# A change to a kernel

A Trainium2 kernel in raw Bass. Each change is traced through the code before it is run; then its result is given, and at the end why.

## The inputs

From the reference program:

~~~python
D_MODEL = 1024
BATCH = 1
SEQ = 1024
DEPTH = 1
MEM_LEN = 256
HEAD_DIM = 64
EPS = 1e-6
N_LRU_HEADS = 6
D_LRU = N_LRU_HEADS * HEAD_DIM
CONV_WIDTH = 4
LRU_C = 8.0
N_SWA_HEADS = 6
N_SWA_KV = 2
SWA_GROUP = N_SWA_HEADS // N_SWA_KV
D_SWA = N_SWA_HEADS * HEAD_DIM
D_SWA_KV = N_SWA_KV * HEAD_DIM
WINDOW = 128
BLOCK = 128
N_MEM_HEADS = 4
D_MEM = N_MEM_HEADS * HEAD_DIM
D_MIX = D_LRU + D_SWA + D_MEM
D_IN = 2 * D_LRU + D_SWA + 2 * D_SWA_KV + D_MEM
N_EXPERTS = 32
TOP_K = 4
D_FF = D_MODEL
SWIGLU_ALPHA = 1.702
SWIGLU_LIMIT = 7.0
MOE_BLOCK = 128
kernel_name = "hymba_style_rglru_swa_sink_mem_moe"
_drawn_inputs = setup_inputs
def setup_inputs(seed: int = 0) -> dict:
    key = jax.random.key(seed)
    ks = jax.random.split(key, 32)
    f32 = jnp.float32
    L = DEPTH
    def nrm(k, shape, scale):
        return jax.random.normal(k, shape, f32) * scale
    def gain(k, shape):
        return 1.0 + 0.05 * jax.random.normal(k, shape, f32)
    u = jax.random.uniform(ks[8], (L, D_LRU), f32, 0.9, 0.999)
    a0 = u ** (1.0 / LRU_C)
    lam = jnp.log(a0) - jnp.log1p(-a0)
    return {
        "x": jax.random.normal(ks[0], (BATCH, SEQ, D_MODEL), f32),
        "mem": jax.random.normal(ks[1], (BATCH, MEM_LEN, D_MODEL), f32),
        "g_mix": gain(ks[2], (L, D_MODEL)),
        "w_in": nrm(ks[3], (L, D_MODEL, D_IN), D_MODEL ** -0.5),
        "conv_w": nrm(ks[4], (L, CONV_WIDTH, D_LRU), CONV_WIDTH ** -0.5),
        "conv_b": nrm(ks[5], (L, D_LRU), 0.02),
        "lru_wa": nrm(ks[6], (L, N_LRU_HEADS, HEAD_DIM, HEAD_DIM), HEAD_DIM ** -0.5),
        "lru_ba": nrm(ks[7], (L, D_LRU), 0.02),
        "lru_wx": nrm(ks[9], (L, N_LRU_HEADS, HEAD_DIM, HEAD_DIM), HEAD_DIM ** -0.5),
        "lru_bx": nrm(ks[10], (L, D_LRU), 0.02),
        "lru_lambda": lam,
        "q_norm_swa": gain(ks[11], (L, HEAD_DIM)),
        "k_norm_swa": gain(ks[12], (L, HEAD_DIM)),
        "swa_sinks": nrm(ks[13], (L, N_SWA_HEADS), 0.5),
        "g_mem": gain(ks[14], (L, D_MODEL)),
        "w_mem_kv": nrm(ks[15], (L, D_MODEL, 2 * D_MEM), D_MODEL ** -0.5),
        "q_norm_mem": gain(ks[16], (L, HEAD_DIM)),
        "k_norm_mem": gain(ks[17], (L, HEAD_DIM)),
        "g_out_lru": gain(ks[18], (L, D_LRU)),
        "g_out_swa": gain(ks[19], (L, D_SWA)),
        "g_out_mem": gain(ks[20], (L, D_MEM)),
        "w_out": nrm(ks[21], (L, D_MIX, D_MODEL), D_MIX ** -0.5),
        "g_ffn": gain(ks[22], (L, D_MODEL)),
        "w_router": nrm(ks[23], (L, D_MODEL, N_EXPERTS), D_MODEL ** -0.5),
        "b_router": nrm(ks[24], (L, N_EXPERTS), 0.01),
        "w1": nrm(ks[25], (L, N_EXPERTS, D_MODEL, 2 * D_FF), D_MODEL ** -0.5),
        "b1": nrm(ks[26], (L, N_EXPERTS, 2 * D_FF), 0.02),
        "w2": nrm(ks[27], (L, N_EXPERTS, D_FF, D_MODEL), D_FF ** -0.5),
        "b2": nrm(ks[28], (L, N_EXPERTS, D_MODEL), 0.02),
    }
def setup_inputs(seed=0):
    import zlib
    import numpy as np
    out = dict(_drawn_inputs(seed))
    spreads = {}
    factors = {'lru_ba': 6.807, 'lru_bx': 3.945, 'swa_sinks': 6.046, 'b1': 6.773, 'b2': 7.801}
    for name, (base, spread) in spreads.items():
        noise = np.random.default_rng([zlib.crc32(name.encode()), seed]).standard_normal(out[name].shape)
        drawn = base * np.exp(spread * noise) if base else spread * noise
        out[name] = __import__('jax').numpy.asarray(drawn.astype(out[name].dtype))
    for name, factor in factors.items():
        out[name] = (out[name] * factor).astype(out[name].dtype)
    return out
~~~

## The kernel

This version passes the check below. Parts that the changes do not touch are left out, as marked.

~~~python
from contextlib import ExitStack
import concourse.bass as bass
from concourse import mybir
F32 = mybir.dt.float32
F32R = mybir.dt.float32r
F16 = mybir.dt.float16
BF16 = mybir.dt.bfloat16
I32 = mybir.dt.int32
U32 = mybir.dt.uint32
ALU = mybir.AluOpType
ACT = mybir.ActivationFunctionType
AX_X = mybir.AxisListType.X
P = 128
D = 1024
S = 1024
NT = S // P
KD = D // P
# ... lines 18 to 21 left out
DL = 384
LT = DL // P
E = 32
TOPK = 4
FF = 1024
HALF = 512
# ... lines 28 to 31 left out
MAXPART = S // PASS
NPASS = 50
XW = D + E
SLOT = 2048
NSLOT = 12
NPART = 2 * NSLOT
# ... lines 38 to 44 stand in the diff
C_GMIX, C_GMEM, C_CONVW, C_CONVB, C_BA, C_BX, C_LAM, C_QS, C_KS, C_QM, C_KM, C_GOL, C_GOS, C_GOM = (
# ... lines 46 to 51 left out
def hymba_layer(nc, x, mem, g_mix, w_in, conv_w, conv_b, lru_wa, lru_ba, lru_wx, lru_bx, lru_lambda,
# ... lines 53 to 55 left out
    with ExitStack() as ctx:
        def sb(name, shape, dt=F32):
            return ctx.enter_context(nc.sbuf_tensor(name, shape, dt))
        def sem(name):
            return ctx.enter_context(nc.semaphore(name))
        ring = sb("ring", [P, RAW * SLOT])
# ... lines 62 to 78 left out
        TE, TPART, TTWO, TDBL, TALL = 0, P, 2 * P, 3 * P, 4 * P
# ... lines 80 to 89 left out
            return early.enter_context(nc.sbuf_tensor(name, shape, dt))
# ... lines 91 to 101 stand in the diff
        scores_sb = ring[:, 0:4608].rearrange("p (b h k) -> p b h k", b=3, h=NQ)
        probsT = ring[:, 4608:6144].rearrange("p (j q) -> p j q", j=12)
        o_sb = ring[:, 6144:6912].rearrange("p (b c) -> p b c", b=2)
        o_sq = ring[:, 11776:12160]
        xs = uT[:, 5:9, :]
        w_mem = uT[:, 9:13, :].rearrange("p a b -> p (a b)").rearrange("p (k c) -> p k c", k=KD)
# ... lines 108 to 140 left out
        b1_cols = km[:, :, :].rearrange("p a b -> p (a b)").rearrange("p (i e) -> p i e", e=E)
        early.close()
        w_hi = [sb(f"w_hi{i}", [P, 2, HALF], F32R) for i in range(SPLIT)]
        w_lo = [sb(f"w_lo{i}", [P, 2, HALF], F32R) for i in range(SPLIT)]
# ... lines 145 to 151 stand in the diff
        xT_hi, xT_lo = ([xT[:, g, w, :, :] for g in range(2)] for w in range(2))
        actT = sb("actT", [P, 2, 2, KD, P], F32R)
        actT_hi, actT_lo = ([actT[:, w, g, :, :] for g in range(2)] for w in range(2))
# ... lines 155 to 158 left out
        ps = ctx.enter_context(nc.psum_tensor("ps", [P, 8, HALF], F32))
        mem_in, w_mem_in, vec_in, rt_in, wout_in, kz_in, b2_in, gbc_in = map(
            sem, "mem_in w_mem_in vec_in rt_in wout_in kz_in b2_in gbc_in".split())
        x_in = [sem(f"x_in{i}") for i in range(2)]
        x_again = [sem(f"x_again{i}") for i in range(2)]
        scanned = sem("scanned")
        wA_in = [sem(f"wA_in{i}") for i in range(2)]
        wB_in = [sem(f"wB_in{i}") for i in range(3)]
        xrow_out = [sem(f"xrow_out{i}") for i in range(2)]
        gates_out, init_out = sem("gates_out"), sem("init_out")
# ... lines 169 to 177 left out
        in_done, in_out = sem("in_done"), sem("in_out")
# ... lines 179 to 181 left out
        gelu_done, ylru, lru_sq, lru_ss = sem("gelu_done"), sem("ylru"), sem("lru_sq"), sem("lru_ss")
        nsq, nss, nroot, normed = sem("nsq"), sem("nss"), sem("nroot"), sem("normed")
# ... lines 184 to 190 left out
        xt_done, xt_out, lg_done, lg_out = map(sem, "xt_done xt_out lg_done lg_out".split())
# ... lines 192 to 195 left out
        hi_ready = sem("hi_ready")
        raw_done = [sem(f"raw_done{i}") for i in range(RAW)]
        w_used, y_half = sem("w_used"), sem("y_half")
        b1_in, b1_zero, b1_plus, b1_hi, b1_lo, sel_ready, b1_turned = map(
            sem, "b1_in b1_zero b1_plus b1_hi b1_lo sel_ready b1_turned".split())
        onehot_ready, ids_done, idx_ready, idxcur_ready, gate_copied = map(
            sem, "onehot_ready ids_done idx_ready idxcur_ready gate_copied".split())
        xg_in = sem("xg_in")
        (scattered, h_free, gel_ready, act_ready, at_done,
         ahi_ready, alo_ready, combined, xgt_done, xhi_ready, xlo_ready) = (
            [sem(f"{n}{g}") for g in range(2)] for n in
            ("scattered h_free gel_ready act_ready at_done "
             "ahi_ready alo_ready combined xgt_done xhi_ready xlo_ready").split())
        vec_ps, vec_ready, lam_in, lam_exp, gw_in, rroot_ready, spread, lru_gained, kz_zero, padded = map(
            sem, "vec_ps vec_ready lam_in lam_exp gw_in rroot_ready spread lru_gained kz_zero padded".split())
        zeroed, moe_step = sem("zeroed"), sem("moe_step")
# ... lines 212 to 220 stand in the diff
        def score_banks(kind):
            return [(h, h + 1) for h in range(0, heads(kind), 2)]
        scb, hc, ytc = [0], [0], [0]
        for kind, _ in items:
# ... lines 225 to 228 left out
        for kind, _ in items:
            ptac.append(ptac[-1] + (heads(kind) // 2 + 1) // 2)
        def whole_of(groups):
            return WHOLE if len(groups) == 1 else ()
# ... lines 233 to 241 stand in the diff
            return ring[:, (h // 2 % RAW) * SLOT + (h % 2) * (SLOT // 2):(h // 2 % RAW) * SLOT + (h % 2 + 1) * (SLOT // 2)].rearrange(
                "p (k c) -> p k c", k=2)
        def pairs_apart(a):
            return a.rearrange("p k (c two) -> p k two c", two=2)
        def halves_of(a):
            return a.rearrange("p k (two c) -> p k two c", two=2)
        def slot(s):
            return ring[:, (s % RAW) * SLOT:(s % RAW + 1) * SLOT].rearrange("p (k c) -> p k c", k=4)
# ... lines 250 to 256 left out
        def load_vectors(eng, which):
            for base, k, at, n, src in vector_rows[which::2]:
                eng.dma_start(vrow[base:base + k, at:at + n], src).then_inc(vec_in, 16)
        block = ctx.enter_context(nc.Block())
        @block.sync
        def _(sp):
# ... lines 263 to 281 stand in the diff
                    sp.dma_start(kz[g][half][half * DH:(half + 1) * DH, :],
                                 uT[g * DH:(g + 1) * DH, K, :]).then_inc(kz_in, 16)
            sp.wait_ge(spread, len(norm_units))
# ... lines 285 to 290 stand in the diff
                if s < 8:
                    src = w1v[bass.ds(e, 1), :, 4 * (s % 2):4 * (s % 2) + 4, HALF * (s // 2):HALF * (s // 2) + HALF]
# ... lines 293 to 295 left out
                sp.dma_start(dst, src.rearrange("o p k c -> (o p) k c")).then_inc(slot_in[s % RAW], 16)
            sp.wait_ge(ylru, LT)
            sp.dma_start(gbc, g_ffn.to_broadcast([P, D])).then_inc(gbc_in, 16)
            sp.wait_ge(lru_ss, 1)
            sp.wait_ge(yt_out, ytc[-1])
# ... lines 301 to 324 left out
        def _(po):
# ... lines 326 to 363 left out
            po.affine_select(out=headrow[:, :, :], in_=headrow[:, :, :], compare_op=ALU.not_equal, fill=1.0, base=0,
# ... lines 365 to 371 stand in the diff
                u = uT[:, LRU + c, :]
                po.wait_ge(ylru, c + 1)
# ... lines 374 to 399 left out
            def gather_x():
                po.wait_ge(zeroed, 2)
                for g in range(2):
                    po.reg_add(last_row, none_reg, S - 1)
                    po.indirect_dma_start(out=xg[:, g, :], out_offset=None, in_=xrows[:, :],
                                          in_offset=by_index(idx_next, g),
# ... lines 406 to 411 stand in the diff
            total = po.value_load(ttab[0:1, TALL:TALL + 1], min_val=1, max_val=NPASS)
            with po.Fori(0, total) as p:
                two = po.value_load(ttab[0:1, bass.ds(p + TTWO, 1)], min_val=0, max_val=1)
# ... lines 415 to 438 left out
        def _(act_e):
# ... lines 440 to 460 left out
            for u in range(4):
                act_e.wait_ge(mkv_done, u + 1)
                dst = km[:, u, :] if u < 2 else vm[:, u - 2, :]
                act_e.activation(dst, ps[:, u, 0:MEM], ACT.Copy).then_inc(mkv_out, 1)
            def take_unit(i):
                h, c = units[i]
# ... lines 467 to 473 stand in the diff
                        act_e.wait_ge(gate_mm, 4 * c + 2 * g + h + 1)
                        if c and g == 0 and h == 0:
                            act_e.wait_ge(scanned, c)
# ... lines 477 to 483 left out
            def norm_square(n):
                t, w, g = normt[n]
                if n == 1:
                    act_e.wait_ge(mkv_out, 4)
                else:
                    act_e.wait_ge(in_out, upos[(1, (K, None, Q, Q + 1, Q + 2, QM, QM + 1)[n])] + 1)
                if n >= 2:
                    act_e.wait_ge(nss, n - 1)
                act_e.activation(sqtmp[:, n % 2, 0:w], t, ACT.Square).then_inc(nsq, 1)
            for i in range(8):
                take_unit(i)
# ... lines 495 to 518 stand in the diff
                act_e.wait_ge(nmx_ready, j + 1)
# ... lines 520 to 528 left out
            def take_probs(j):
                kind, b = items[j]
                for k in range(0, heads(kind) // 2, 2):
# ... lines 532 to 534 left out
                    act_e.activation(probsT[:, 4 * k:4 * k + 4, :], ps[:, 4, :].rearrange("p (a b) -> p a b", a=4),
                                     ACT.Copy).then_inc(pt_act, 1)
            def take_o(j):
# ... lines 538 to 542 left out
                act_e.activation(o_sq[:, 0:w], o_sb[:, j % 2, 0:w], ACT.Square,
# ... lines 544 to 549 stand in the diff
                    take_o(j - 1)
# ... lines 551 to 555 left out
            for i in range(NT):
# ... lines 557 to 562 left out
                for m in range(2):
# ... lines 564 to 566 left out
                    act_e.activation(xrT[i % 2][:, 4 * m:4 * m + 4, :],
                                     ps[:, 6, :].rearrange("p (a b) -> p a b", a=4), ACT.Copy).then_inc(xt_out, 1)
            act_e.wait_ge(ex_in, 1)
            act_e.activation(ex[:, :, :], ex[:, :, :], ACT.Exp).then_inc(ex_done, 1)
            for i in range(2):
                act_e.wait_ge(gt_done, 4 * i + 4)
                act_e.wait_ge(padded, 2)
# ... lines 574 to 581 stand in the diff
            act_e.wait_ge(w_used, SPLIT)
            act_e.preload_act_table(ACT.Gelu_apprx_sigmoid)
            for s in range(LEAD):
                act_e.wait_ge(slot_in[s // 2], 16)
                act_e.activation(halves_of(w_hi[s][:, :, :]), pairs_apart(part(s)), ACT.Copy).then_inc(hi_ready, 1)
            act_e.wait_ge(ttab_ready, 1)
            take_xhi(1, 0, 4)
            act_e.wait_ge(b1_turned, 1)
            act_e.wait_ge(gates_out, 16)
            act_e.activation(b1_cols, ps[:, 7, :].rearrange("p (i e) -> p i e", e=E), ACT.Copy)
            act_e.wait_ge(b1_plus, 1)
            act_e.wait_ge(lg_done, NT)
            act_e.activation(b1w[:, :].rearrange("p (j two c) -> p j two c", j=4, two=2),
                             b1_raw.rearrange("p (j c two) -> p j two c", j=4, two=2), ACT.Copy).then_inc(b1_hi, 1)
            act_e.wait_ge(init_out, 16 * NT)
            total = act_e.value_load(ttab[0:1, TALL:TALL + 1], min_val=1, max_val=NPASS)
            with act_e.Fori(0, total) as p:
                two = act_e.value_load(ttab[0:1, bass.ds(p + TTWO, 1)], min_val=0, max_val=1)
# ... lines 600 to 602 left out
                pieces = (act_e.snap(p * 4), act_e.snap(dbl * 4))
                def body(groups):
# ... lines 605 to 615 left out
                    def gelu(j):
                        for g in groups:
                            act_e.wait_ge(h_free[g], pieces[g] + (j + 3))
                            if j >= 2:
                                act_e.wait_ge(act_ready[g], pieces[g] + (j - 1))
                            act_e.activation(gel[:, g, j % 2, :], hm[:, g, j % 2, 0:HALF // 2],
                                             ACT.Gelu_apprx_sigmoid).then_inc(gel_ready[g], 1)
                    def take_ahi(j):
                        if j and len(groups) == 2:
                            for f in range(2):
                                act_e.wait_ge(act_ready[f], pieces[f] + (j + 1))
                                act_e.activation(actT[:, 0, :, 2 * j + f, :],
                                                 act[:, f, j % 2, :].rearrange("p (g t) -> p g t", g=2),
                                                 ACT.Copy).then_inc(ahi_ready[f], 1)
# ... lines 630 to 636 stand in the diff
                        if b == 0:
# ... lines 638 to 640 left out
                        else:
                            act_e.wait_ge(w_used, p24 + (SPLIT + NPART))
                        for g in groups:
                            act_e.activation(y[:, g, b * HALF:(b + 1) * HALF], ps[:, y_bank(groups, g, b), :], ACT.Copy,
                                             scale=gate_cur[:, g:g + 1]).then_inc(combined[g], 1)
# ... lines 646 to 669 left out
        def _(pe):
# ... lines 671 to 688 left out
            def x_transposes(h):
                pe.wait_ge(scaled, 2 + h)
                for k in range(KD):
                    b = bank_of_transposes()
# ... lines 693 to 699 stand in the diff
            for u in range(4):
                for k in range(KD):
                    if u < 2:
                        m = pe.matmul(ps[:, u, 0:MEM], w_mem[:, k, u * P:(u + 1) * P], memT_v[:, k, :],
                                      start=k == 0, stop=k == KD - 1)
                    else:
# ... lines 706 to 733 stand in the diff
# ... lines 734 to 743 left out
            def norm_sum(n):
                t, w, g = normt[n]
                if n == 0:
                    pe.wait_ge(pool_const, NPOOLC)
                    pe.wait_ge(gate_act, 4 * LT)
                pe.wait_ge(nsq, n + 1)
                for h in range(w // HALF):
                    m = pe.matmul(ps[0:NH, 4 + h, :], headcol[:, NH - 2 * n:2 * NH - 2 * n],
                                  sqtmp[:, n % 2, h * HALF:(h + 1) * HALF],
                                  start=n == 0, stop=n == len(normt) - 1)
                m.then_inc(nss, 1)
            def norm_spread(u):
                h, n = norm_units[u]
                pe.wait_ge(rroot_ready, h + 1)
                if u >= 4:
                    pe.wait_ge(normed, u - 3)
# ... lines 760 to 782 stand in the diff
                kind, b = items[j]
                for k, hs in enumerate(score_banks(kind)):
# ... lines 785 to 790 stand in the diff
                            qs = uT[:, Q + h // 2, b * P:(b + 1) * P]
# ... lines 792 to 827 left out
            def transpose_o(j):
# ... lines 829 to 834 left out
# ... lines 835 to 840 stand in the diff
# ... lines 841 to 845 left out
            pe.wait_ge(lru_sq, LT)
            for i in range(NT):
                for c in range(LT):
                    m = pe.matmul(ps[:, 0, i:i + 1], lru_tmp[:, 3 + c, i * P:(i + 1) * P], ones[:, 0:1],
# ... lines 850 to 856 stand in the diff
            pe.wait_ge(rt_in, 16 * NRT)
            def project(i):
                kk = 0
# ... lines 860 to 915 left out
            for i in range(NT):
                for half in range(2):
# ... lines 918 to 920 left out
                    pe.matmul(ps[:, 2 + u % 2, :], gatesT[:, i * P:(i + 1) * P], b2_sb[:, half * HALF:(half + 1) * HALF],
                              start=True, stop=True).then_inc(init_mm, 1)
            pe.wait_ge(b1_plus, 1)
            pe.wait_ge(lg_out, NT)
            for i in range(2 * KD):
                m = pe.transpose(ps[:, 7, i * E:(i + 1) * E],
                                 b1_raw[0:E, (i // 2) * 2 * P:(i // 2 + 1) * 2 * P].rearrange("p (c two) -> p two c", two=2)[:, i % 2, :],
                                 ident[0:E, 0:E])
            m.then_inc(b1_turned, 1)
            def transpose_x(g, bank):
                for k in range(KD):
                    m = pe.transpose(ps[:, bank + k // 4, k % 4 * P:(k % 4 + 1) * P], xg[:, g, k * P:(k + 1) * P],
                                     ident[:, :])
                m.then_inc(xgt_done[g], 1)
            def three(acc, hi, lo, whi, wlo, first, last, shared=False):
                pe.matmul(acc, hi, whi, start=first, stop=False, skip_group_check=shared)
                pe.matmul(acc, hi, wlo, start=False, stop=False, skip_group_check=shared)
                return pe.matmul(acc, lo, whi, start=False, stop=last, skip_group_check=shared)
# ... lines 939 to 942 left out
            with pe.Fori(0, total) as p:
# ... lines 944 to 948 left out
                halves = (pe.snap(p * 2), pe.snap(dbl * 2))
                nth = (p, dbl)
                def body(groups):
                    whole = whole_of(groups)
                    def wait_words(h):
                        s = h // 2
                        if s in whole:
                            pe.wait_ge(slot_in[s % RAW], p32 + 16 * (s // RAW + 1))
                        else:
                            pe.wait_ge(raw_done[s % RAW], uses + (2 * (s // RAW) + h % 2 + 1))
# ... lines 959 to 967 stand in the diff
                                                 act[:, g, j % 2, a * P:(a + 1) * P], ident[:, :])
                            m.then_inc(at_done[g], 1 if len(groups) == 1 else 4)
                    def up(s, g):
# ... lines 971 to 978 stand in the diff
                        acc = ps[:, 2 * (j % 2) + g, :]
                        if kh == 1:
# ... lines 981 to 983 left out
                            pe.matmul(acc, sel[:, :], b1w[:, j * HALF:(j + 1) * HALF], start=False, stop=False)
                        for k in range(4):
                            kk = 4 * kh + k
# ... lines 987 to 1008 stand in the diff
                                    acc = ps[:, 2 * (j % 2) + f, c0:c0 + HALF // 2].rearrange("p (g t) -> p g t", g=2)
                                    c0 += f * P
                                    for k in range(2):
                                        kk = 2 * (h % 4) + k
                                        hi, lo = xT[:, :, 0, kk, :], xT[:, :, 1, kk, :]
                                        whi, wlo = (w[h % SPLIT][:, k, c0:c0 + P] for w in (w_hi, w_lo))
                                        m = three(acc, whi, wlo, hi, lo, kk == 0 and o == 0, kk == KD - 1, True)
                            m.then_inc(w_used, counted(h, whole))
# ... lines 1017 to 1036 stand in the diff
                            m.then_inc(y_half, 1)
# ... lines 1038 to 1049 stand in the diff
                        if len(groups) == 2:
# ... lines 1051 to 1058 left out
                    for g in range(2):
                        pe.wait_ge(combined[g], halves[g] + 2)
                    transpose_x(0, next_x_bank(groups))
# ... lines 1062 to 1068 stand in the diff
                        down(8, 1)
# ... lines 1070 to 1081 left out
        def _(dve):
# ... lines 1083 to 1167 left out
            for u, (h, n) in enumerate(norm_units):
                t, w, g = normt[n]
                dve.wait_ge(spread, u + 1)
                if n == 1:
# ... lines 1172 to 1177 left out
                    m.then_inc(normed, 1)
                else:
# ... lines 1180 to 1190 stand in the diff
            link(dve.tensor_scalar(st[:, 88:94], sinkb[:, :], -1.0, None, ALU.mult))
            def softmax_in(j):
# ... lines 1193 to 1195 left out
                for k, hs in enumerate(score_banks(kind)):
# ... lines 1197 to 1203 stand in the diff
                    dst = scores_sb[:, j % 3, hs[0]:hs[-1] + 1, :]
# ... lines 1205 to 1249 left out
            def take_y(j):
                kind, b = items[j]
                dve.wait_ge(yt_done, j + 1)
                base, g = (Q, C_GOS) if kind == "swa" else (QM, C_GOM)
                for t in range(heads(kind) // 2):
                    dve.tensor_scalar(uT[:, base + t, b * P:(b + 1) * P], ps[:, 7, t * P:(t + 1) * P], col(g + t), None,
# ... lines 1256 to 1261 stand in the diff
                softmax_out(j)
# ... lines 1263 to 1379 left out
            def minus_hi(lo, x, hi):
                return dve.tensor_tensor(lo, x, hi.bitcast(F32), ALU.subtract)
# ... lines 1382 to 1396 left out
            for u in range(2 * NT):
                i, half = u // 2, u % 2
# ... lines 1399 to 1407 stand in the diff
            minus_hi(b1_words, b1_raw[E:2 * E, :].rearrange("p (j c two) -> p j two c", j=4, two=2),
# ... lines 1409 to 1411 left out
            with dve.Fori(0, total) as p:
                e = dve.value_load(ttab[0:1, bass.ds(p + TE, 1)], min_val=0, max_val=E - 1)
                two = dve.value_load(ttab[0:1, bass.ds(p + TTWO, 1)], min_val=0, max_val=1)
                dbl = dve.value_load(ttab[0:1, bass.ds(p + TDBL, 1)], min_val=0, max_val=NPASS)
                p24 = dve.snap(p * NPART)
                pieces = (dve.snap(p * 4), dve.snap(dbl * 4))
                used = dve.snap(p * NPART + SPLIT)
                uses = dve.snap(p * (NPART // RAW))
                def body(groups):
# ... lines 1421 to 1450 left out
                    def times_gelu(j):
                        for g in groups:
# ... lines 1453 to 1456 left out
                            elif j >= 2:
                                dve.wait_ge(at_done[g], pieces[g] + (j - 1))
# ... lines 1459 to 1461 left out
                    def take_alo(j):
                        if j and len(groups) == 2:
                            for f in range(2):
                                dve.wait_ge(ahi_ready[f], pieces[f] + (j + 1))
# ... lines 1466 to 1476 stand in the diff
                    def take_gates():
                        dve.wait_ge(combined[0], p * 2 + 2)
                        dve.wait_ge(combined[1], dbl * 2 + 2)
# ... lines 1480 to 1535 left out
~~~

## The check

Each version is built for the chip and then run in the instruction-level simulator with its race detector on. The run must end, and the outputs must be finite and agree with the reference within bounds. A version can fail by a data race, a semaphore race, a deadlock, NaN or inf, wrong values, a read of memory that it has not written, or a refusal by the build. The simulator fills memory that was never written with NaN and refuses most reads of bytes that still belong to an earlier tile.

## Change 1, to the kernel above

~~~diff
--- before.py
+++ after.py
@@ -38,7 +38,7 @@
 RAW = 6
 SPLIT = 8
 LEAD = 6
-WHOLE = (5, 7)
+WHOLE = (8, 10)
 AHEAD_OOB = 1 << 20
 LRU, GATE, Q, K, V, QM = 0, 3, 6, 9, 10, 11
 NCT = 13
@@ -91,11 +91,12 @@
         work = sb_early("work", [P, 14336])
         uT = sb_early("uT", [P, NCT, S])
         xh = sb_early("xh", [P, NT, D])
-        wB = ring[:, 0:7168].rearrange("p (k c) -> p k c", k=KD)
+        wB = ring[:, 0:6144].rearrange("p (k c) -> p k c", k=KD)
+        wV = ring[:, 6144:7168].rearrange("p (k c) -> p k c", k=KD)
         mem_sb = ring[:, 7168:9216].rearrange("p (t d) -> p t d", t=2)
         sqtmp = ring[:, 9216:11264].rearrange("p (i t) -> p i t", i=2)
         band = ring[:, 11264:11776].rearrange("p (i k) -> p i k", i=2)
-        wA = work[:, 0:6144].rearrange("p (k c) -> p k c", k=KD)
+        wA = [work[:, 3072 * i:3072 * (i + 1)].rearrange("p (k c) -> p k c", k=KD) for i in range(2)]
         xnT = work[:, 6144:14336].rearrange("p (k t) -> p k t", k=KD)
         w_out_sb = work[:, 6144:14336].rearrange("p (k c) -> p k c", k=KD)
         lru_tmp = work[:, 0:6144].rearrange("p (i t) -> p i t", i=6)
@@ -145,7 +146,7 @@
         xg = sb("xg", [P, 2, XW])
         onehot = sb("onehot", [P, NT, PASS], F16)
         iota_s = sb("iota_s", [P, S + PASS], F16)
-        xT_f = sb("xT_f", [P, KD // 2, P])
+        actT_f = sb("actT_f", [P, 4, P])
         b1w = sb("b1w", [P, 2 * FF], F32R)
         limit = sb("limit", [P, 2, HALF // 2])
         xT = sb("xT", [P, 2, 2, KD, P], F32R)
@@ -212,9 +213,11 @@
         units = [(h, LRU + c) for h in range(2) for c in range(LT)]
         units += [(h, c) for c in (K, Q, Q + 1, Q + 2, QM, QM + 1, GATE, GATE + 1, GATE + 2, V) for h in range(2)]
         upos = {u: i for i, u in enumerate(units)}
+        def unit_bank(i):
+            return i % 4 if units[i][1] != V else 6 + units[i][0]
         normt = [(uT[:, K, :], S, C_KS), (km[:, :, :].rearrange("p a b -> p (a b)"), 2 * MEM, C_KM)]
         normt += [(uT[:, Q + i, :], S, C_QS) for i in range(3)] + [(uT[:, QM + i, :], S, C_QM) for i in range(2)]
-        norm_units = [(h, n) for h in range(2) for n, (_, w, _) in enumerate(normt) if h < w // HALF]
+        norm_units = [(0, 0), (1, 0)] + [(h, n) for h in range(2) for n, (_, w, _) in enumerate(normt) if n and h < w // HALF]
         items = [(kind, b) for b in range(NT) for kind in ("swa", "mem")]
         def heads(kind):
             return NQ if kind == "swa" else NM
@@ -233,9 +236,9 @@
         def next_x_bank(groups):
             return 5 if len(groups) == 1 else 4
         def ids_bank(groups):
-            return 3 if len(groups) == 1 else 6
+            return 7 if len(groups) == 1 else 6
         def y_bank(groups, g, b):
-            return 4 * b + g if len(groups) == 2 else 1 + 3 * b
+            return 6 - 4 * b + g if len(groups) == 2 else 1 + 3 * b
         def counted(h, whole):
             return 3 if h % 2 == 0 and h // 2 - 1 in whole else 1
         def part(h):
@@ -263,19 +266,18 @@
             load_vectors(sp, 0)
             sp.dma_start(mem_sb, mem[0].rearrange("(t p) d -> p t d", p=P)).then_inc(mem_in, 16)
             xv = x[0].rearrange("(t p) d -> p t d", p=P)
+            sp.dma_start(w_mem, w_mem_kv[0].rearrange("(k p) c -> p k c", p=P)).then_inc(w_mem_in, 16)
             sp.dma_start(xh[:, 0:4, :], xv[:, 0:4, :]).then_inc(x_in[0], 16)
-            sp.dma_start(w_mem, w_mem_kv[0].rearrange("(k p) c -> p k c", p=P)).then_inc(w_mem_in, 16)
-            sp.dma_start(xh[:, 4:8, :], xv[:, 4:8, :]).then_inc(x_in[1], 16)
             wv = w_in[0].rearrange("(k p) c -> p k c", p=P)
             def load_wA(i):
-                sp.dma_start(wA[:, :, i * DL:(i + 1) * DL], wv[:, :, i * DL:(i + 1) * DL]).then_inc(wA_in[i], 16)
+                sp.dma_start(wA[i], wv[:, :, i * DL:(i + 1) * DL]).then_inc(wA_in[i], 16)
             load_wA(0)
-            for i, (a, b) in enumerate(((384, 640), (0, 384), (640, 896))):
-                sp.dma_start(wB[:, :, a:b], wv[:, :, 768 + a:768 + b]).then_inc(wB_in[i], 16)
+            sp.dma_start(xh[:, 4:8, :], xv[:, 4:8, :]).then_inc(x_in[1], 16)
+            for i, (a, b, c) in enumerate(((384, 512, 1152), (0, 384, 768), (512, 768, 1408))):
+                sp.dma_start(wB[:, :, a:b], wv[:, :, c:c + b - a]).then_inc(wB_in[i], 16)
             load_wA(1)
-            sp.wait_ge(in_done, len(units))
-            sp.dma_start(w_out_sb, w_out[0].rearrange("(k p) c -> p k c", p=P)).then_inc(wout_in, 16)
-            sp.wait_ge(normed, norm_units.index((1, 0)) + 1)
+            sp.dma_start(wV, wv[:, :, 1280:1408]).then_inc(wout_in, 16)
+            sp.wait_ge(normed, 2)
             sp.wait_ge(kz_zero, 5)
             for g in range(2):
                 for half in range(2):
@@ -285,6 +287,8 @@
             sp.wait_ge(scanned, LT)
             for i in range(2):
                 sp.dma_start(xh[:, 4 * i:4 * i + 4, :], xv[:, 4 * i:4 * i + 4, :]).then_inc(x_again[i], 16)
+            sp.wait_ge(in_done, len(units))
+            sp.dma_start(w_out_sb, w_out[0].rearrange("(k p) c -> p k c", p=P)).then_inc(wout_in, 16)
             w1v = w1[0].rearrange("e (k p) c -> e p k c", p=P)
             w2v = w2[0].rearrange("e (k p) c -> e p k c", p=P)
             def load_slot(e, s):
@@ -365,7 +369,7 @@
                              pattern=[[-1, NH], [0, DH]], channel_multiplier=1).then_inc(pool_const, 1)
             po.memset(kmz[:, :, :], 0.0).then_inc(kz_zero, 1)
             po.memset(kz[1][0], 0.0).then_inc(kz_zero, 1)
-            po.wait_ge(in_done, upos[(1, GATE + 2)] + 1)
+            po.wait_ge(in_done, upos[(1, LRU + 2)] + 1)
             for t in (kz[0][0], kz[0][1], kz[1][1]):
                 po.memset(t, 0.0).then_inc(kz_zero, 1)
             for c in range(LT):
@@ -406,6 +410,10 @@
                                           bounds_check=last_row, oob_is_err=False).then_inc(xg_in, 16)
             po.wait_ge(idx_ready, 1)
             gather_x()
+            for s in range(LEAD):
+                po.wait_ge(hi_ready, s + 1)
+                po.tensor_tensor(halves_of(w_lo[s][:, :, :]), pairs_apart(part(s)), halves_of(w_hi[s][:, :, :].bitcast(F32)),
+                                 ALU.subtract).then_inc(raw_done[s // 2], 1)
             po.wait_ge(init_out, 16 * NT)
             po.memset(no_index[:, :], 0).then_inc(zeroed, 1)
             po.wait_ge(zeroed, 5)
@@ -467,7 +475,7 @@
                 act_e.wait_ge(in_done, i + 1)
                 if i == 0:
                     act_e.wait_ge(sq_sum, 10)
-                act_e.activation(uT[:, c, h * HALF:(h + 1) * HALF], ps[:, i % 4, :], ACT.Copy).then_inc(in_out, 1)
+                act_e.activation(uT[:, c, h * HALF:(h + 1) * HALF], ps[:, unit_bank(i), :], ACT.Copy).then_inc(in_out, 1)
             def lru_gates(c):
                 for g, bias in ((0, C_BA), (1, C_BX)):
                     for h in range(2):
@@ -495,24 +503,30 @@
             act_e.wait_ge(dve_const, 1)
             for c in range(LT):
                 lru_gates(c)
-                for i in range(8 + 3 * c, 11 + 3 * c):
-                    take_unit(i)
+                if c < 2:
+                    for i in range(8 + 3 * c, 11 + 3 * c):
+                        take_unit(i)
             norm_square(0)
             norm_square(1)
-            for i in range(17, 22):
-                take_unit(i)
-                norm_square(i - 15)
-            take_unit(22)
+            take_unit(14)
+            take_unit(15)
+            norm_square(2)
+            norm_square(3)
+            take_unit(16)
+            norm_square(4)
+            norm_square(5)
+            take_unit(17)
+            norm_square(6)
+            take_unit(18)
             for h in range(2):
                 act_e.wait_ge(nss, len(normt))
                 act_e.activation(rroot[0:NH, h * HALF:(h + 1) * HALF], ps[0:NH, 4 + h, :],
                                  ACT.Sqrt, bias=col(C_EPS)[0:NH], scale=1.0 / DH).then_inc(nroot, 1)
-            take_unit(23)
+            for i in range(19, 24):
+                take_unit(i)
             for c in range(LT):
                 act_e.wait_ge(in_out, upos[(1, GATE + c)] + 1)
                 act_e.activation(uT[:, GATE + c, :], uT[:, GATE + c, :], ACT.Gelu_apprx_tanh).then_inc(gelu_done, 1)
-            take_unit(24)
-            take_unit(25)
             def exps(j):
                 kind, b = items[j]
                 nh = heads(kind)
@@ -544,6 +558,8 @@
                                  accum_out=st[:, 96 + j:97 + j]).then_inc(o_ss, 1)
             exps(0)
             exps(1)
+            take_unit(24)
+            take_unit(25)
             for j in range(len(items)):
                 take_probs(j)
                 if j:
@@ -574,8 +590,6 @@
                 act_e.activation(gatesT[0:E, i * HALF:(i + 1) * HALF], ps[0:E, i, :], ACT.Copy).then_inc(gt_out, 1)
             def take_xhi(n, g, bank):
                 act_e.wait_ge(xgt_done[g], n)
-                if g == 0:
-                    act_e.activation(xT_f[:, :, :], ps[:, bank + 1, :].rearrange("p (a b) -> p a b", a=4), ACT.Copy)
                 act_e.activation(xT_hi[g][:, :, :], ps[:, bank:bank + 2, :].rearrange("p m (a b) -> p (m a) b", a=4),
                                  ACT.Copy).then_inc(xhi_ready[g], 1)
             act_e.wait_ge(op_done, 6 * NT)
@@ -630,7 +644,7 @@
                             return
                         for g in groups:
                             act_e.wait_ge(at_done[g], pieces[g] + (j + 1))
-                            act_e.activation(actT_hi[g][:, 2 * j:2 * j + 2, :],
+                            act_e.activation(actT_f[:, j:j + 2, :] if 8 + j in whole else actT_hi[g][:, 2 * j:2 * j + 2, :],
                                              ps[:, 7 - g, 0:256].rearrange("p (a b) -> p a b", a=2),
                                              ACT.Copy).then_inc(ahi_ready[g], 1)
                     def combine(b):
@@ -693,7 +707,6 @@
                     for t in range(4):
                         m = pe.transpose(ps[:, b, t * P:(t + 1) * P], xs[:, t, k * P:(k + 1) * P], ident[:, :])
                     m.then_inc(tr_done, 1)
-            x_transposes(0)
             pe.wait_ge(w_mem_in, 16)
             pe.wait_ge(tr_out, 4)
             pe.wait_ge(vec_ready, 1)
@@ -706,28 +719,32 @@
                         m = pe.matmul(ps[:, u, 0:MEM], memT_v[:, k, (u - 2) * P:(u - 1) * P], w_mem[:, k, MEM:2 * MEM],
                                       start=k == 0, stop=k == KD - 1)
                 m.then_inc(mkv_done, 1)
-            x_transposes(1)
+            x_transposes(0)
             def unit(i):
                 h, c = units[i]
                 if i < 4:
                     pe.wait_ge(mkv_out, i + 1)
-                else:
+                elif c != V:
                     pe.wait_ge(in_out, i - 3)
                 pe.wait_ge(tr_out, 4 + 8 * (h + 1))
                 if c < 6:
                     pe.wait_ge(wA_in[c // 3], 16)
-                    w = wA[:, :, c * P:(c + 1) * P]
+                    w = wA[c // 3][:, :, c % 3 * P:(c % 3 + 1) * P]
+                elif c == V:
+                    pe.wait_ge(wout_in, 16)
+                    w = wV
                 else:
-                    pe.wait_ge(wB_in[{K: 0, V: 0, Q: 1, Q + 1: 1, Q + 2: 1}.get(c, 2)], 16)
-                    w = wB[:, :, (c - 6) * P:(c - 5) * P]
+                    pe.wait_ge(wB_in[{K: 0, Q: 1, Q + 1: 1, Q + 2: 1}.get(c, 2)], 16)
+                    at = (c - 6 if c < V else c - 7) * P
+                    w = wB[:, :, at:at + P]
                 if c == V:
                     for t in range(4):
                         for k in range(KD):
-                            m = pe.matmul(ps[:, i % 4, t * P:(t + 1) * P], xnT[:, k, (4 * h + t) * P:(4 * h + t + 1) * P],
+                            m = pe.matmul(ps[:, unit_bank(i), t * P:(t + 1) * P], xnT[:, k, (4 * h + t) * P:(4 * h + t + 1) * P],
                                           w[:, k, :], start=k == 0, stop=k == KD - 1)
                 else:
                     for k in range(KD):
-                        m = pe.matmul(ps[:, i % 4, :], w[:, k, :], xnT[:, k, h * HALF:(h + 1) * HALF],
+                        m = pe.matmul(ps[:, unit_bank(i), :], w[:, k, :], xnT[:, k, h * HALF:(h + 1) * HALF],
                                       start=k == 0, stop=k == KD - 1)
                 m.then_inc(in_done, 1)
             def gate_products(c):
@@ -760,23 +777,22 @@
                 pe.matmul(ps[:, 4 + u % 4, :], headrow[:, 2 * n:2 * n + 2, :].rearrange("p a b -> p (a b)"),
                           rroot[:, h * HALF:(h + 1) * HALF], start=True, stop=True).then_inc(spread, 1)
             for i in range(8):
+                if i == 2:
+                    x_transposes(1)
                 unit(i)
             for c in range(LT):
                 gate_products(c)
-                for i in range(8 + 3 * c, 11 + 3 * c):
+                for i in range(8 + 3 * c, min(11 + 3 * c, 16)):
                     unit(i)
-            for n in range(len(normt)):
-                norm_sum(n)
-                unit(17 + n)
-            for u in range(4):
-                norm_spread(u)
-            unit(24)
-            for u in range(4, 8):
-                norm_spread(u)
-            unit(25)
-            for u in range(8, len(norm_units)):
-                norm_spread(u)
-            pe.wait_ge(in_out, len(units))
+            for ns, i in (((0, 1), 16), ((2, 3), 17), ((4, 5), 18), ((6,), 19)):
+                for n in ns:
+                    norm_sum(n)
+                unit(i)
+            unit(20)
+            for k, us in enumerate((range(0, 5), range(5, 9), range(9, len(norm_units)))):
+                for u in us:
+                    norm_spread(u)
+                unit(21 + k)
             pe.wait_ge(normed, len(norm_units))
             pe.wait_ge(kz_in, 64)
             def scores(j):
@@ -785,6 +801,8 @@
                     u = scb[j] + k
                     if u >= 4:
                         pe.wait_ge(sc_out, u - 3)
+                    else:
+                        pe.wait_ge(in_out, 21 + u)
                     for n, h in enumerate(hs):
                         lo = P if kind == "swa" and b == 0 else 0
                         if kind == "swa":
@@ -835,6 +853,9 @@
                 m.then_inc(yt_done, 1)
             scores(0)
             scores(1)
+            unit(24)
+            unit(25)
+            pe.wait_ge(in_out, len(units))
             for j in range(len(items)):
                 transpose_probs(j)
                 if j + 2 < len(items):
@@ -850,7 +871,7 @@
                                   start=c == 0, stop=c == LT - 1)
             m.then_inc(lru_ss, 1)
             groups = ([LRU, LRU + 1, LRU + 2], [Q, Q + 1, Q + 2], [QM, QM + 1])
-            pe.wait_ge(wout_in, 16)
+            pe.wait_ge(wout_in, 32)
             pe.wait_ge(lru_gained, LT)
             pe.wait_ge(grp_ms, 1)
             pe.wait_ge(yt_out, ytc[-1])
@@ -959,9 +980,11 @@
                     def transpose_act(j):
                         for g in groups:
                             pe.wait_ge(act_ready[g], pieces[g] + (j + 1))
-                            if j:
+                            if j and 7 + j in whole:
+                                pe.wait_ge(ahi_ready[g], pieces[g] + j)
+                            elif j:
                                 pe.wait_ge(alo_ready[g], pieces[g] + j)
-                            elif g:
+                            else:
                                 pe.wait_ge(idx_ready, p + 2)
                             for a in range(2):
                                 m = pe.transpose(ps[:, 7 - g, a * P:(a + 1) * P],
@@ -971,8 +994,10 @@
                         j, kh = s // 2, s % 2
                         wait_words(2 * s)
                         if kh == 0:
-                            if j == 0:
-                                pe.wait_ge(combined[g], halves[g] + 1)
+                            if j == 0 and g:
+                                pe.wait_ge(combined[0], halves[0] + 1)
+                            elif j == 1:
+                                pe.wait_ge(combined[0], halves[0] + 2)
                             pe.wait_ge(h_free[g], pieces[g] + (j + 1))
                             if j == 0:
                                 pe.wait_ge(xlo_ready[g], nth[g] + 1)
@@ -987,22 +1012,18 @@
                             h = 2 * s + k // 2
                             if k == 2:
                                 wait_words(h)
-                            if s in whole:
-                                m = pe.matmul(acc.rearrange("p (two c) -> p two c", two=2), xT_f[:, k, :],
-                                              pairs_apart(slot(s))[:, k, :, :], start=kk == 0, stop=kk == KD - 1)
-                            else:
-                                m = three(acc, xT_hi[g][:, kk, :], xT_lo[g][:, kk, :],
-                                          w_hi[h % SPLIT][:, k % 2, :], w_lo[h % SPLIT][:, k % 2, :], kk == 0, kk == KD - 1)
-                                if k % 2 and g == groups[-1]:
-                                    m.then_inc(w_used, counted(h, whole))
-                        if g == groups[-1] and s in whole:
-                            m.then_inc(raw_done[s % RAW], 2)
+                            m = three(acc, xT_hi[g][:, kk, :], xT_lo[g][:, kk, :],
+                                      w_hi[h % SPLIT][:, k % 2, :], w_lo[h % SPLIT][:, k % 2, :], kk == 0, kk == KD - 1)
+                            if k % 2 and g == groups[-1]:
+                                m.then_inc(w_used, counted(h, whole))
                     def up_turned(s):
                         j, kh = s // 2, s % 2
                         for h in (2 * s, 2 * s + 1):
                             wait_words(h)
                             for f in range(2):
                                 if h % 4 == 0:
+                                    if j == 1:
+                                        pe.wait_ge(combined[f], halves[f] + 2)
                                     pe.wait_ge(h_free[f], pieces[f] + (j + 1))
                                 for o in range(2):
                                     c0 = o * (HALF // 2)
@@ -1017,20 +1038,29 @@
                     def down(s, b):
                         j = s - 8
                         for g in groups:
-                            if b == 0:
-                                if j == 0 or len(groups) == 1:
-                                    pe.wait_ge(alo_ready[g], pieces[g] + (j + 1))
-                                if j == 0 and len(groups) == 2:
-                                    pe.wait_ge(h_free[g], pieces[g] + 5)
+                            if b == 0 and s in whole:
+                                pe.wait_ge(ahi_ready[g], pieces[g] + (j + 1))
+                            elif b == 0 and (j == 0 or len(groups) == 1):
+                                for n in groups:
+                                    pe.wait_ge(alo_ready[n], pieces[n] + (j + 1))
+                            if j == 0 and b and len(groups) == 2:
+                                pe.wait_ge(h_free[g], pieces[g] + 6)
                             for k in range(2):
                                 h = 2 * s + k
+                                acc = ps[:, y_bank(groups, g, b), :]
+                                first, last = j == 0 and k == 0, j == 3 and k == 1
                                 if b == 0:
                                     wait_words(h)
                                     if j and len(groups) == 2:
                                         pe.wait_ge(alo_ready[k], pieces[k] + (j + 1))
-                                m = three(ps[:, y_bank(groups, g, b), :], actT_hi[g][:, 2 * j + k, :],
+                                if s in whole:
+                                    m = pe.matmul(acc, actT_f[:, j + k, :], slot(s)[:, 2 * k + b, :], start=first, stop=last)
+                                    if b and k:
+                                        m.then_inc(raw_done[s % RAW], 2)
+                                    continue
+                                m = three(acc, actT_hi[g][:, 2 * j + k, :],
                                           actT_lo[g][:, 2 * j + k, :], w_hi[h % SPLIT][:, b, :],
-                                          w_lo[h % SPLIT][:, b, :], j == 0 and k == 0, j == 3 and k == 1)
+                                          w_lo[h % SPLIT][:, b, :], first, last)
                                 if b and g == groups[-1]:
                                     m.then_inc(w_used, counted(h, whole))
                         if b == 0 and j == 3:
@@ -1038,12 +1068,15 @@
                     up(0, 0)
                     pe.wait_ge(idx_ready, p + 1)
                     if len(groups) == 2:
+                        for g in groups:
+                            pe.wait_ge(combined[g], halves[g] + 1)
                         transpose_x(1, 6)
                         up(1, 0)
                         up(0, 1)
                         token_ids(p + 2, ids_bank(groups))
                         up(1, 1)
                     else:
+                        pe.wait_ge(combined[1], halves[1] + 1)
                         token_ids(p + 2, ids_bank(groups))
                         up(1, 0)
                     for s in range(2, 8):
@@ -1062,7 +1095,6 @@
                     down(8, 0)
                     if len(groups) == 2:
                         down(9, 0)
-                        pe.wait_ge(xlo_ready[0], p + 2)
                         down(8, 1)
                         down(9, 1)
                     else:
@@ -1180,11 +1212,6 @@
                     th = t[:, h * HALF:(h + 1) * HALF]
                     dve.scalar_tensor_tensor(out=th, in0=th, scalar=col(g), in1=ps[:, 4 + u % 4, :],
                                              op0=ALU.mult, op1=ALU.mult).then_inc(normed, 1)
-            for c in range(LT):
-                u = uT[:, LRU + c, :]
-                dve.wait_ge(scanned, c + 1)
-                dve.wait_ge(gelu_done, c + 1)
-                dve.tensor_tensor(u, u, uT[:, GATE + c, :], ALU.mult).then_inc(ylru, 1)
             scale = DH ** -0.5
             dve.wait_ge(rt_in, 16 * NRT)
             dve.wait_ge(pool_const, NPOOLC)
@@ -1197,7 +1224,7 @@
                     n = len(hs)
                     dve.wait_ge(sc_done, scb[j] + k + 1)
                     if j == 0 and k == 0:
-                        dve.wait_ge(in_done, len(units))
+                        dve.wait_ge(in_done, 24)
                     if j >= 3 and k == 0:
                         dve.wait_ge(pt_done, ytc[j - 2])
                     src = ps[:, (scb[j] + k) % 4, :].rearrange("p (h k) -> p h k", h=n)
@@ -1256,6 +1283,11 @@
                                       ALU.mult).then_inc(yt_out, 1)
             softmax_in(0)
             softmax_in(1)
+            for c in range(LT):
+                u = uT[:, LRU + c, :]
+                dve.wait_ge(scanned, c + 1)
+                dve.wait_ge(gelu_done, c + 1)
+                dve.tensor_tensor(u, u, uT[:, GATE + c, :], ALU.mult).then_inc(ylru, 1)
             for j in range(len(items)):
                 if j:
                     normalise(j - 1)
@@ -1399,9 +1431,6 @@
                 dve.wait_ge(init_mm, u + 1)
                 hh = xh[:, i, half * HALF:(half + 1) * HALF]
                 dve.tensor_tensor(hh, ps[:, 2 + u % 2, :], hh, ALU.add).then_inc(init_ready, 1)
-            for s in range(LEAD):
-                dve.wait_ge(hi_ready, s + 1)
-                minus_hi(halves_of(w_lo[s][:, :, :]), pairs_apart(part(s)), halves_of(w_hi[s][:, :, :])).then_inc(raw_done[s // 2], 1)
             take_xlo(1, 0, 4)
             dve.wait_ge(b1_hi, 1)
             b1_words = b1w[E:2 * E, :].rearrange("p (j two c) -> p j two c", j=4, two=2)
@@ -1466,11 +1495,13 @@
                                 minus_hi(actT[:, 1, :, 2 * j + f, :], act[:, f, j % 2, :].rearrange("p (g t) -> p g t", g=2),
                                          actT[:, 0, :, 2 * j + f, :]).then_inc(alo_ready[f], 1)
                             return
+                        if 8 + j in whole:
+                            return
                         for g in groups:
                             dve.wait_ge(ahi_ready[g], pieces[g] + (j + 1))
                             minus_hi(actT_lo[g][:, 2 * j:2 * j + 2, :],
                                      ps[:, 7 - g, 0:256].rearrange("p (a b) -> p a b", a=2),
-                                     actT_hi[g][:, 2 * j:2 * j + 2, :]).then_inc(alo_ready[g], 1)
+                                     actT_hi[g][:, 2 * j:2 * j + 2, :]).then_inc(alo_ready[g], 2 if 7 + j in whole else 1)
                     def select_expert():
                         dve.tensor_tensor(sel[:, :], ident[:, bass.ds(e, 1)].to_broadcast([P, P]),
                                           ident[:, bass.ds(e + E, 1)].to_broadcast([P, P]), ALU.add).then_inc(sel_ready, 1)
~~~

### Trace

1. Inventory, in the diff's order.
   - `WHOLE` moves from (5, 7) to (8, 10).
   - `wB` shrinks to ring 0:6144, `wV` takes 6144:7168, and `wA` becomes two contiguous blocks of work.
   - `actT_f` replaces `xT_f`, with the same byte count.
   - `unit_bank`, the `norm_units` order, `ids_bank` and `y_bank` change.
   - SP: load order, a `wV` load on `wout_in`, `normed` 2, and `w_out` loaded later.
   - Pool: kz memsets wait for fewer units, and the `w_lo` lead conversion is added.
   - Activation: unit order changes, and V is taken after `exps(1)`.
   - PE: transposes, units, norms, V, `up`, `down` and their waits change.
   - Vector: `ylru` moves, softmax waits for 24, the lead conversion goes, and `alo_ready` counts change.

2. Do the weight columns still match? Input columns are LRU 0, GATE 384, Q 768, K 1152, V 1280, QM 1408. The loads put K at `wB` 384:512, Q at 0:384, QM (1408:1664) at 512:768 and V in `wV`. `at` gives Q 0, K 384, QM (11-7)*128 = 512. `wA[c // 3]` gives three blocks each. All columns agree.

3. Is `wout_in` ambiguous? V waits for 16. The second DMA is issued only after `in_done` 26, which follows both V units, and the projection waits for 32. The two phases are ordered.

4. Can the kz memsets hit live weights? The address of kz is left out. `wA[1]` is work 3072:6144, which GATE still needs. `lru_tmp[:, 3 + c]` uses that part later, so three 1024-wide kz tiles fit the other half, work 0:3072. After `in_done` 6 only `wA[1]` is live. This is consistent, though it rests on an unseen address.

5. Do V's bytes and banks collide? Units run LRU 0-5, K 6-7, Q 8-13, QM 14-17, GATE 18-23, V 24-25. V writes banks 6 and 7. The PE has already waited for all 13 `normed`, so the spread banks 4-7 are consumed. Scores u = 0..3 wait for `in_out` 21+u, the evacuation of unit 20+u in bank u. Vector writes `scores_sb` (ring 0:4608) after `in_done` 24, when every `wB` reader is done. `o_sb` overlaps `wV`, but Vector writes it after `take_unit(25)`, which waited for `in_done` 26. `probsT` needs `wB` finished, which it is. `w_out_sb` replaces `xnT` after 26.

6. Do the norms deadlock? Activation takes up to 13, squares 0 and 1, takes 14 and 15, squares 2 and 3, takes 16, squares 4 and 5, takes 17, squares 6, takes 18, then does Sqrt.
   The PE issues 14 and 15 before its sums, then sums 0,1; unit 16 (`in_out` 13); sums 2,3; unit 17 (14); sums 4,5; unit 18 (15); sum 6; unit 19 (16); unit 20 (17). Square 5 needs `in_out` 16, already reached, and square 6 needs 18 after unit 17. Each wait names an earlier event.

7. Is the new `norm_units` right? It holds 2+6+5 = 13 entries. Spreads 0 and 1 are the K halves, so `normed` 2 covers the DMA from `uT[:, K]`. Spread 1 uses bank 5 after `rroot_ready` 2, past the second Sqrt.

8. Could moving `x_transposes(1)` behind units 0 and 1 hang? Those units need `mkv_out` 1 and 2. If Activation had to evacuate the second transpose half before its `mkv_done` loop, there would be a cycle. Its lines 440-460 and the `tr_out` increments are left out. The old order let transposes precede `mkv_out` without touching banks 0-3, so their banks are separate. The printed lines show no cycle, and this stays a residual risk.

9. Does moving `ylru` stall anything? Vector needs `gelu_done`, which Activation signals before `exps(0)`. SP waits for `in_done` 26 before `ylru`, and PE units 24 and 25 depend on neither. No cycle forms.

10. The Pool conversion: is it legal and ordered? All operands are SBUF, so the Trainium skill's ban on GpSimd in PSUM does not apply. `hi_ready` s+1 follows Activation's wait for `slot_in`, so raw words and `w_hi[s]` are written. The fp32 subtraction is the old one. Activation passed `op_done` 6*NT and `w_used` SPLIT before it, which covers the old readers of the space as far as printed. Pool waits after `gather_x`, so the x path that Activation needs later has been issued. `raw_done[0]` gets 2 from Pool; Vector's next increment to it is for slot 6, whose load must follow those two. No foreign increment meets the first waits.

11. Single group, whole slots 8 and 10. `actT_f[:, j:j+2]` writes tiles 0,1 for j=0 and 2,3 for j=2; `down` reads `j + k`, the same tiles. `slot(s)[:, 2 * k + b, :]` matches half k, word b of `part`. Both operands are F32. `alo_ready` gets 0, 2, 0, 2: slot 9 waits for +2, slot 11 for +4. `transpose_act` j=1 and 3 wait for `ahi_ready` +1 and +3, and j=2 for `alo_ready` +2. `raw_done` gains 2 at b=1, k=1, after all four reads. `counted` gives 3 at h=18 and h=22, a pass total of 24. Last trip j=3 is not whole, so `y_half` is still attached.

12. Bank reuse, single group. h uses 0 and 2, y uses 1 and 4, next x uses 5-6, ids and act transposes use 7. The `else` now makes `transpose_act(0)` wait for `idx_ready` p+2, and transposes follow ids. A prior double pass's y in 7 is guarded by `combined[1]` +1, in 6 by the later +2 waits, and in 2 by `combined[0]` +2 at j=1.

13. Bank reuse, two groups. b=0 uses 6,7 and b=1 uses 2,3. Is group 1's act transpose in bank 6 consumed before group 0's y? The old wait was per group; now `for n in groups` waits for both `alo_ready`. Ids in bank 6 precede that transpose through `idx_ready` p+2. For b=1, j=3's h occupies 2,3; `gelu(j)` waits for j+3, so `h_free` +6 means j=3 was read. The next pass waits in `up_turned` for `combined[f]` +2, and before `transpose_x(1, 6)` for +1 on both. Next x is in 4,5, which y no longer touches, so the removed `xlo_ready[0]` wait has no job here; `up(0, 0)` waits for it next pass.

14. Does `elif j == 1` miss bank 3? It names only `combined[0]`. The printed group-1 calls of `up` are s=0 and 1, hence j=0, and `up_turned` waits for each f. `up(0, 1)` on bank 1 follows a single pass's y there through `combined[0]` +1. The dispatch for s of 2 and above is partly left out but matches `up_turned`.

15. Weighing: no printed line leads to a failure. The riskiest new access is y for group 0 in bank 6 over group 1's transposed activations, closed by `pe.wait_ge(alo_ready[n], pieces[n] + (j + 1))` for both n. The residual risks are the unseen transpose evacuation (hang), the kz address, and the old tenants of `w_lo` (race). The forecast is a pass.

Verdict before the run: it passes the check (chance of passing: 78 in 100).

### Result

The version failed with a data race.

~~~text
PsumBankConflict: PSUM bank conflict (core 0): PE WRITE(ps) and the earlier Activation READ(ps) both use PSUM bank 7, partitions 0-31, and nothing orders them: the earlier instruction is Activation instruction #258 and engine PE is only synchronized with Activation instructions through #257.
Prior Instruction I-1004 : ACT Activation wait:S[gates_out]>=16 out=[dt.float32@km_set:[[512, 128], [1, 512]]] in=[dt.float32@ps_set+3584:[[4096, 128], [1, 512]], 0, 1, 0] func=ActivationFunctionType.Copy 
Current Instruction I-3769 :  PE Matmult wait:S[onehot_ready]>=R[PE_tmp_3766] out=[dt.float32@ps_set+3584:[[4096, 128], [1, 1]]] in=[dt.float16@tokid_set:[[8, 128], [1, 1]], dt.float16@onehot_set:[[2048, 128], [1, 128]]] start_tensor_calc=True stop_tensor_calc=False tile_size=(128, 128) tile_position=(0, 0) 
~~~

## Trying a fix

The message sets a PE write to bank 7, a `token_ids` matmul on `onehot`, against Activation instruction #258. That is the `b1_cols` copy: it waits for `gates_out` 16, reads `ps[:, 7, :]` and increments nothing. PE knows Activation only through #257. The changed `ids_bank` sets this off: a single group now uses bank 7 instead of 3, and its `token_ids` comes before `up(1, 0)`. Neither `idx_ready` nor the `combined` waits, met by zero counts on the first trip, include the copy. A repair must make PE wait for an Activation event after it. The next Activation instruction, the `b1w` copy, increments `b1_hi`, and Activation runs in order. Waiting beside `idx_ready` p+1 also covers the two-group `transpose_x(1, 6)`, whose second half writes bank 7 with the same gap in the printed waits.

~~~diff
--- before.py
+++ after.py
@@ -1068,4 +1068,5 @@
                     up(0, 0)
                     pe.wait_ge(idx_ready, p + 1)
+                    pe.wait_ge(b1_hi, 1)
                     if len(groups) == 2:
                         for g in groups:
~~~

`b1_hi` reaches 1 only after the `b1w` copy, which follows the bank 7 read on Activation, so both first writers of bank 7 are ordered after it. That copy needs `b1_turned`, `b1_plus`, `gates_out` and `lg_done`, none of which a loop step supplies in the printed code, so no cycle is seen. Later trips find the count already met. The main risk is a second fault in the changed banks or whole slots, which this early stop hid. Chance of passing: 66 in 100.

The patched version passed the check.

The run confirms the added order; the patched version was not run on a chip. It cures the fault. On the first trip PE now also waits for the `b1w` copy, which does not touch bank 7. "met by zero counts on the first trip" is false: those waits ask for 1. "must" is too strong, since an increment on the `b1_cols` copy, or another bank, would serve too. The extra order for `transpose_x(1, 6)` was not tested alone.

## Why change 1 failed

The rule is the checker's: two engines' accesses to one PSUM bank and quadrant must be ordered. The PSUM page of the Trainium skill agrees for a TensorE write and a ScalarE read in one bank and quadrant: an overlap raises an error and mostly spoils the read. Before the change the single-group ids stayed out of the bank that the prologue reads. The results on a chip could be wrong when the two overlap.

The trace in hindsight. Step 12 went wrong. It says "ids and act transposes use 7" and checks the ids' write there only against y of an earlier double pass. It assumed that every earlier user of bank 7 belongs to the loop. The prologue's read of that bank was visited by no step, though it is printed and visibly lacks an increment.

In the kernel before the change, the first printed bank-7 writer of the single-group body was `transpose_act`, which waits for `act_ready`, and that follows a gelu that Activation issues after the copy. The ids already ran ahead of that wait; moving them into bank 7 put a write there without the protection.

Step 15's "no printed line leads to a failure" is false for the same reason: it ranked a loop access as riskiest and listed the residual races without PSUM bank 7. The counts in steps 7 and 11 hold: 13 norm units, the `alo_ready` sums and the `counted` total of 24.

To carry over. When a change moves a loop's PSUM write to another bank, check its first trip against the other engines' last reads and writes of that bank before the loop, especially an access that increments no semaphore.
